# A change to a kernel

A Trainium2 kernel in Tile. Each change is traced through the code before it is run; then its result is given, and at the end why.

## The inputs

From the reference program:

~~~python
D_MODEL = 2048
BATCH = 1
SEQ = 256
DEPTH = 1
DEC_BATCH = 8
DEC_SEQ = 4
PAST_LEN = 2048
PAGE_SIZE = 128
EXPAND = 2
D_MIX = EXPAND * D_MODEL
D_RET = D_MIX // 2
D_RWKV = D_MIX - D_RET
RET_HEADS = 8
RET_HEAD_DIM = D_RET // RET_HEADS
RWKV_HEAD_DIM = 64
RWKV_HEADS = D_RWKV // RWKV_HEAD_DIM
DECAY_LORA = max(32, int(round(1.8 * math.sqrt(D_RWKV) / 32)) * 32)
A_LORA = DECAY_LORA
RET_CHUNK = 128
ROPE_THETA = 10000.0
NORM_EPS = 1e-6
GN_EPS = 1e-5
RWKV_GN_EPS = 64e-5
RET_Q = 0
RET_K = RET_Q + D_RET
RET_V = RET_K + D_RET
RET_G = RET_V + D_RET
RW_R = RET_G + D_RET
RW_K = RW_R + D_RWKV
RW_V = RW_K + D_RWKV
RW_G = RW_V + D_RWKV
RW_WD = RW_G + D_RWKV
RW_AD = RW_WD + DECAY_LORA
N_IN = RW_AD + A_LORA
N_SHIFT = 3 * D_RWKV + DECAY_LORA + A_LORA
kernel_name = 'hymba_retention_rwkv7_adaln_step'
_first_inputs = setup_inputs
_narrow_inputs = setup_inputs
~~~

The reference program's inputs, by name, type and shape:

~~~text
x_prompt: float32 [1, 256, 2048]
x_sample: float32 [8, 4, 2048]
c_prompt: float32 [1, 2048]
c_sample: float32 [8, 2048]
state_ret: float32 [1, 8, 8, 256, 256]
state_rwkv: float32 [1, 8, 32, 64, 64]
state_shift: float32 [1, 8, 2048]
norm_w: float32 [1, 2048]
w_ada: float32 [1, 2048, 6144]
b_ada: float32 [1, 6144]
w_in: float32 [1, 2048, 16576]
mu_shift: float32 [1, 6336]
w0_decay: float32 [1, 2048]
w2_decay: float32 [1, 96, 2048]
a0: float32 [1, 2048]
a2: float32 [1, 96, 2048]
k_k: float32 [1, 2048]
k_a: float32 [1, 2048]
r_k: float32 [1, 32, 64]
ln_x_w: float32 [1, 2048]
ln_x_b: float32 [1, 2048]
w_out: float32 [1, 4096, 2048]
final_norm_w: float32 [2048]
~~~

## The kernel

This version passes the check below. Parts that the changes do not touch are left out, as marked.

~~~python
import math
from contextlib import ExitStack
import numpy as np
import concourse.bass as bass
import concourse.tile as tile
from concourse import mybir
from concourse._compat import with_exitstack
F32 = mybir.dt.float32
F32R = mybir.dt.float32r
AF = mybir.ActivationFunctionType
ALU = mybir.AluOpType
AX = mybir.AxisListType
PSUM = bass.MemoryType.PSUM
P = 128
D = 2048
KT = D // P
TP = 256
NB = 8
TS = 4
NS = NB * TS
NR = TP + NS
C_PREV = 0
C_PR = NB
C_SM = NB + TP
NH = NB + NR
# ... lines 26 to 31 left out
CH = 32
HB = CH // 2
NC = TP // CH
LAMBDA = math.exp(-0.5)
def _consts():
# ... lines 37 to 45 left out
    pos = np.concatenate([np.arange(TP), np.tile(2048 + np.arange(TS), NB)]).astype(np.float32)
# ... lines 47 to 51 left out
    s, t = p[:, None] % CH, np.arange(CH)[None, :]
    same = (s // TS) == (t // TS)
    add("mwkv", np.concatenate([s < t, s <= t, (s < t) & same, (s <= t) & same], axis=1))
# ... lines 55 to 69 left out
    add("eps", np.concatenate([epsp, epss[:, None, :]], axis=1).transpose(0, 2, 1))
# ... lines 71 to 76 left out
    add("hl", np.stack(cols, axis=1))
    add("m16", (p[:, None] % 32) >= 16)
    add("amask", (p[:, None] % 64) < 32)
    add("bmask", (p[:, None] % CH) // TS == np.arange(NB)[None, :])
# ... lines 81 to 84 left out
    return np.concatenate([a for _, a in parts], axis=1), where
# ... lines 86 to 96 left out
):
# ... lines 98 to 100 left out
    MUL, ADD, SUB = ALU.mult, ALU.add, ALU.subtract
# ... lines 102 to 104 left out
    pacc = ctx.enter_context(tc.tile_pool(name="pacc", bufs=3, space=PSUM))
    ptp = ctx.enter_context(tc.tile_pool(name="ptp", bufs=3, space=PSUM))
    pch = ctx.enter_context(tc.tile_pool(name="pch", bufs=2, space=PSUM))
    yp = ctx.enter_context(tc.tile_pool(name="yp", bufs=1))
    mx = ctx.enter_context(tc.tile_pool(name="mx", bufs=1))
    rw_ctx = ctx.enter_context(ExitStack())
    rwp = rw_ctx.enter_context(tc.tile_pool(name="rw", bufs=1))
    hp_ctx = ctx.enter_context(ExitStack())
    hp_ = hp_ctx.enter_context(tc.tile_pool(name="hp", bufs=1, side="right"))
    def tps(name):
# ... lines 115 to 120 stand in the diff
        V.scalar_tensor_tensor(out=out, in0=in0, scalar=scalar, in1=in1, op0=op0, op1=op1)
    def ts(eng, out, in0, s1, s2, op0, op1=None):
        if op1 is None:
            eng.tensor_scalar(out=out, in0=in0, scalar1=s1, scalar2=None, op0=op0)
        else:
            eng.tensor_scalar(out=out, in0=in0, scalar1=s1, scalar2=s2, op0=op0, op1=op1)
    def act(out, in_, func, scale=1.0, bias=0.0):
        S.activation(out=out, in_=in_, func=func, bias=bias, scale=scale)
    c9 = lambda t: t.rearrange("p (c t) -> p c t", t=CH)
    bb = lambda t: t.rearrange("p (b t) -> p b t", t=TS)
    r128 = lambda ap: ap.rearrange("a (n f) -> (a n) f", f=P)
    quad = lambda h, i: slice(64 * h + 32 * i, 64 * h + 32 * i + 32)
    hs2 = [slice(0, 64), slice(64, 128)]
    ha2 = [slice(0, 32), slice(64, 96)]
    cst0 = cp.tile([P, CFIRST], F32, name="cst0")
    cst1 = cp.tile([P, CONSTS.shape[1] - CFIRST], F32, name="cst1")
    def K(name):
        o, n = CW[name]
        return cst0[:, o:o + n] if o < CFIRST else cst1[:, o - CFIRST:o - CFIRST + n]
    idn = K("ident")
# ... lines 141 to 146 left out
    modS = rwp.tile([P, 32, 9], F32, tag="on", name="modS")
# ... lines 148 to 152 left out
    HS = rwp.tile([P, KT, 9], F32, tag="itmp", name="HS")
# ... lines 154 to 164 left out
    def account(eng, cost):
        c = cur[0]
        t = max([clk[eng], clk["PE"]] + [v if e != eng else v - LAT + c.dep for e, v in c.done.items() if eng != "PE"])
        clk[eng] = t + cost
        if eng == "PE":
            recent.append((t, cost * weight[0]))
        c.done[eng] = t + cost + LAT
    def free(ap):
        n = 1
# ... lines 174 to 180 stand in the diff
        small[0] = n < 128
        weight[0] = 0.3 if m <= 64 and kk <= 64 and n <= 64 else 1.0
# ... lines 183 to 192 stand in the diff
            return (free(k["out"]) / 0.96 + 128) * 1e-3
        return (free(k["in_"] if name == "tensor_reduce" else a[1] if name == "bn_stats" else (k["out"] if "out" in k else a[0])) / 0.96 + 62) * 1e-3
    def c_act(name, a, k):
        return (free(k["out"] if "out" in k else a[0]) * 0.94 + 100) * 1e-3
    def c_pool(name, a, k):
        n = free(k["out"] if "out" in k else a[0])
        if k.get("op") == ALU.pow:
            pow_end[0] = max(clk["POOL"], cur[0].ready()) + n * 0.182
        return (n * (182 if k.get("op", k.get("op0")) == ALU.pow else 2.2) + 70) * 1e-3
# ... lines 202 to 210 left out
    V, S = Eng("DVE", nc.vector, c_dve), Eng("ACT", nc.scalar, c_act)
    G, T = Eng("POOL", nc.gpsimd, c_pool), Eng("PE", nc.tensor, c_pe)
# ... lines 213 to 215 left out
    SP = 99
    SPC = 1.2
# ... lines 218 to 224 left out
    def spawn(gen, delay=0):
        active.append([gen, Ctx(), clk["PE"] + 0.7 * delay, None, None])
# ... lines 227 to 234 left out
    PART, CHAIN = "part", "chain"
# ... lines 236 to 263 left out
    def flag(name):
        flags[name] = cur[0].ready()
    def wait(*names):
        while not all(n in flags for n in names):
            yield
        cur[0].done["flag"] = max(flags[n] for n in names)
        yield
    def pace(us=0.7):
        cur[0].done["DMA"] = clk["PE"] + us
        yield
# ... lines 274 to 289 left out
    ADA_TAGS = ("b4", "vkt", "s0b", "s0b", "AR", "BKt", "SC", "BK", "UV", "XR")
    class Block:
        def __init__(self, src, slots, after=None, before=None, is_split=True, width=512):
            self.src, self.slots, self.after = src, slots, ({} if after is None else after)
# ... lines 294 to 296 left out
        def load(self):
            if self.tag is None:
                self.raw = wp.tile([P, 512], F32, tag="raw", name="raw", bufs=RAW)
            else:
                self.raw = mx.tile([P, 1024], F32, tag=self.tag, name="raw", bufs=ADA_TAGS.count(self.tag))
            k = self.src.shape[0] // P
            load(out=self.raw[:, :self.width].rearrange("p (k c) -> p k c", k=k),
                 in_=self.src.rearrange("(k p) c -> p k c", p=P))
            self.there = dma(self.width * 1.43e-3)
        def prep(self, step, slack=False):
# ... lines 307 to 309 left out
            a = slice(0, self.width)
            old, cur[0] = cur[0], Ctx()
            if step == 0:
                self.hi = wp.tile([P, 512], F32R, tag="hi", name="whi", bufs=SPL)
                S.copy(self.hi[:, a], self.raw[:, a])
            else:
                self.lo = wp.tile([P, 512], F32R, tag="lo", name="wlo", bufs=SPL)
                pool = clk["DVE"] > clk["PE"] + VC and pool_free() < clk["PE"] + PB
                tt(G if pool else V, self.lo[:, a], self.raw[:, a], self.hi[:, a].bitcast(F32), SUB)
                self.free = cur[0].ready()
            cur[0] = old
    def wblocks(src, ncol, kgroups, widths, rhs, n, evacs, before=None, spare=None, kc=2, merge=True):
# ... lines 322 to 324 left out
        for ki, k0 in enumerate(kgroups):
            slots, after = [], {}
            blk = Block(src[k0 * P:(k0 + kc) * P], slots, after, before if ki == 0 else None, width=kc * ncol)
# ... lines 328 to 337 left out
            def slot(part, ki=ki):
                for b, k, j, k2, kind in part:
                    w, o = widths[j], sum(widths[:j])
                    first = k == kgroups[0] and kind == 0
                    if first:
                        pool, tag = {"ch": (pch, "ch"), "tp": (ptp, "tp")}.get(spare[j] if spare else "", (pacc, "acc"))
                        accs[j] = pool.tile([P, 512], F32, tag=tag, name="acc2" if spare else "acc")
                    a = slice(k2 * ncol + o, k2 * ncol + o + w)
                    rh, rl = rhs(k)
                    mm(accs[j][:w, :n], (b.lo if kind == 2 else b.hi)[:, a], rl if kind == 1 else rh,
# ... lines 348 to 403 left out
    def ada_blocks(n):
        out, box = [], {}
        per = 4 if n < 16 else 2
        nb = KT // per
        for kb in range(nb):
# ... lines 409 to 413 left out
            def slot(kb=kb, blk=blk):
                k0 = per * kb
                if k0 == 0 or per == 2 and kb % 2 == 0:
                    box["ps"] = tps("adaps")
                ps = box["ps"]
                for k in range(k0, k0 + per):
                    mm(ps[32 * (k % 4):32 * (k % 4) + 32, 0:256], cT[:, 9 * k:9 * k + 32],
# ... lines 421 to 438 left out
        def fin(t):
# ... lines 440 to 444 left out
            src = ps2[:, 0:32].rearrange("p (f i) -> p f i", f=2)[:, :, 0:9]
# ... lines 446 to 455 left out
    c9h = [mx.tile([9, 1024], F32, tag=t, name="c9") for t in ("AR", "BKt")]
# ... lines 457 to 466 left out
    xs, ssr = yf[0:NS, 2 * D:3 * D], yf[0:NB, 3 * D:4 * D]
# ... lines 468 to 486 left out
        th = mx.tile([9, 1024], F32, tag="SC", name="th")
# ... lines 488 to 502 left out
    for i, a in enumerate((xt[0], xt[1], xs)):
        n = a.shape[0]
        for hh, acc in enumerate((st, st2)):
            junk = mx.tile([P, 1024], F32, tag="BK" if hh else "UV", name="junk")
            S.activation(out=junk[:n], in_=a[:, hh * 1024:(hh + 1) * 1024], func=AF.Square, accum_out=acc[:n, i:i + 1])
    tt(G, st, st, st2, ADD)
    ts(G, st, st, 1.0 / D, 1e-6, MUL, ADD)
    tt(G, st, st, nhalf[:, 0:4], ALU.pow)
    for i, a in enumerate((xt[0], xt[1], xs)):
        ts(V, a, a, st[:a.shape[0], i:i + 1], None, MUL)
    ps = tps("pps2")
    T.transpose(ps[:, 0:96], pr2, idn[0:96, 0:96])
# ... lines 515 to 519 left out
    def hnorm(k):
        f = slice(k * P, (k + 1) * P)
        ps = tps("hps")
        T.transpose(ps[:, C_PR:C_PR + P], xt[0][:, f], idn)
        T.transpose(ps[:, C_PR + P:C_PR + 2 * P], xt[1][:, f], idn)
        T.transpose(ps[:, C_SM:C_SM + NS], xs[:, f], idn[0:NS, 0:NS])
        T.transpose(ps[:, 0:NB], ssr[:, f], idn[0:NB, 0:NB])
        hf = rwp.tile([P, NH], F32, tag="wc", name="hf", bufs=2)
        S.copy(hf[:, 0:NB], ps[:, 0:NB])
        ts(V, hf[:, C_PR:C_SM], ps[:, C_PR:C_SM], modS[:, 16 + k, 0:1], modS[:, k, 0:1], MUL, ADD)
        sv = bb(hf[:, C_SM:])
        tt(V, sv, bb(ps[:, C_SM:C_SM + NS]), modS[:, 16 + k, 1:9].unsqueeze(2).to_broadcast([P, NB, TS]), MUL)
        tt(V, sv, sv, modS[:, k, 1:9].unsqueeze(2).to_broadcast([P, NB, TS]), ADD)
        S.copy(Hhi[:, k, :], hf)
        tt(V, Hlo[:, k, :], hf, Hhi[:, k, :].bitcast(F32), SUB)
        G.tensor_copy(HS[:, k, 0:1], hf[:, C_SM - 1:C_SM])
        G.tensor_copy(HS[:, k, 1:9], sv[:, :, TS - 1])
    def h_gen(k):
        yield from wait(("ada", k // 2), ("ada", 8 + k // 2))
        hnorm(k)
        yield
        flag(("h", k))
    def mixed(acc, dst, w, mu, omu):
        act(dst[:w], acc[:w, C_PR:NH], AF.Identity, scale=omu)
# ... lines 544 to 546 left out
        stt(dv[:, :, 0], acc[:w, 0:NB], mu, dv[:, :, 0], MUL, ADD)
    def w_tile(name, tag="wc"):
        return rwp.tile([P, NH], F32, tag=tag, name=name, bufs=2)[:, 0:NR]
    def silu2(dst, ps):
        t = w_tile("sgt")
        act(t, ps, AF.Tanh, scale=0.5)
        act(dst, ps, AF.Copy, scale=0.5)
# ... lines 554 to 557 left out
    def in_group(c0, shift, evacs, before=None, ncol=256, widths=(P, P), spare=None, merge=True):
        return wblocks(w_in[0, :, c0:c0 + ncol], ncol, KG, widths, shift_rhs if shift else plain_rhs,
                       NH if shift else NR, evacs, before, spare, merge=merge)
    def lora_evac(j, acc):
# ... lines 562 to 565 left out
        else:
            flag("lora")
    eps_ = []
    for i in range(2):
        ep = rwp.tile([P, NC, 33], F32, name=f"ep{i}")
        es = rwp.tile([P, NB, 5], F32, name=f"es{i}")
# ... lines 572 to 574 left out
    keep = rwp.tile([P, NR], F32, name="keep")
    V.memset(keep, 1.0)
    V.memset(keep[:, 0:TP:CH], 0.0)
    V.memset(keep[:, TP:NR:TS], 0.0)
    def shift_gen():
        for g in range(4):
            ps = tps("shp")
            for i in range(4):
                T.transpose(ps[0:9, i * P:(i + 1) * P], HS[:, 4 * g + i, :], idn)
            so = mx.tile([9, 512], F32, tag="b4", name="sho")
            S.copy(so, ps[0:9, :])
# ... lines 586 to 589 left out
    def rwkv_blocks(q):
        f0 = 256 * q
        PT = [2 * q, 2 * q + 1]
        B = {"q": q}
# ... lines 594 to 599 left out
        def before():
            if q > 0:
                drain(("bk", q - 1))
            B["w2"] = w2 = rwp.tile([LORA, 2, 256], F32, tag="w2", name="w2")
# ... lines 604 to 606 left out
            B["em"] = rwp.tile([P, 2, NR], F32, tag="em", name="em")
            B["ta"] = rwp.tile([P, 2, NR], F32, tag="ta", name="ta")
            B["dec"] = [rwp.tile([P, 16], F32, tag=f"dec{p}", name="dec", bufs=2) for p in range(2)]
            spawn(lora_gen(), 4)
            spawn(main_gen())
        def load_state():
            spawn(state_gen())
        def state_gen():
            if q > 0:
                yield from wait(("out", q - 1, 0), ("out", q - 1, 1))
            B["s0r"] = []
            for p in range(2):
                s0r = rwp.tile([P, NB, 2, 32], F32, tag=f"s0r{p}", name="s0r")
                for h in range(2):
                    for kh in range(2):
                        for vh in range(2):
                            load(out=s0r[64 * h + 32 * kh:64 * h + 32 * kh + 32, :, vh, :],
# ... lines 624 to 626 left out
                            yield from pace()
                B["s0r"].append(s0r)
            cur[0].done["DMA"] = t
            yield
            flag(("s0r", q))
        def evac(what):
            def f(j, acc):
                if what == "g":
                    silu2(sg[:, j, :], acc[:, :NR])
                else:
                    i = "rkv".index(what)
                    if what != "r" and j == 0:
                        if q > 0:
                            drain(("bps", q - 1))
                        B[what + "w"] = rwp.tile([P, 2, NR], F32, tag=what + "w", name=what + "w")
# ... lines 642 to 644 left out
                if j == 1:
                    flag((what, q))
            return f
        def lora_gen():
# ... lines 649 to 651 left out
            yield from wait("lora")
            if q > 0:
                yield from wait(("bps", q - 1))
            t1s = []
            for p in range(2):
                zps = tps("zps")
                mm(zps[:, 0:NR], w2[:, 0, p * P:(p + 1) * P], twd)
                t1 = w_tile("t1", "wb")
                act(t1, zps[:, 0:NR], AF.Tanh, scale=0.5, bias=w0h(p))
                t1s.append(t1)
                yield
                aps = tps("aps")
                mm(aps[:, 0:NR], w2[:, 1, p * P:(p + 1) * P], tad)
                act(ta[:, p], aps[:, 0:NR], AF.Tanh, scale=0.5, bias=a0h(p))
                yield
            for p in range(2):
# ... lines 668 to 672 left out
                act(ep[:, :, 1:33], c9(la[:, 0:TP]), AF.Exp, scale=-0.5 * LAMBDA)
                act(es[:, :, 1:5], bb(la[:, TP:NR]), AF.Exp, scale=-0.5 * LAMBDA)
                act(em[:, p], la, AF.Exp, scale=0.5 * LAMBDA)
                yield
                V.tensor_copy(B["dec"][p][:, 0:8], ep[:, :, 32])
                V.tensor_copy(B["dec"][p][:, 8:16], es[:, :, 4])
            flag(("la", q))
        def main_gen():
            em, ta = B["em"], B["ta"]
            yield from wait(("k", q))
            kw = B["kw"]
            yield
            if q == 0:
                yield from shift_gen()
            sqs = []
            for p in range(2):
                sq = w_tile("sq", "wa")
                act(sq, kw[:, p], AF.Square, scale=kkc(p))
                sqs.append(sq)
            yield
            yield from head_sum(sqs, lambda p: sqs[p], True)
# ... lines 694 to 697 left out
            yield from wait(("la", q))
            if q > 0:
                yield from wait(("ops", q - 1))
            AR = mx.tile([P, 2, 9, 2, CH], F32, tag="AR", name="AR")
            for p in range(2):
                ep, es = eps_[p]
                stt(AR[:, p, 0:8, 0, :], c9(kkn[p][:, 0:TP]), -1.0, ep[:, :, 0:32], MUL, MUL)
                stt(bb(AR[:, p, 8, 0, :]), bb(kkn[p][:, TP:NR]), -1.0, es[:, :, 0:4], MUL, MUL)
                yield
            kps = []
            for p in range(2):
                kp = w_tile("kp", "wb")
                act(kp, ta[:, p], AF.Identity, scale=kah(p), bias=kaq(p))
# ... lines 711 to 714 left out
            yield from wait(("r", q))
            for p in range(2):
                ep, es = eps_[p]
                tt(V, AR[:, p, 0:8, 1, :], c9(r[:, p, 0:TP]), ep[:, :, 1:33], MUL)
                tt(V, bb(AR[:, p, 8, 1, :]), bb(r[:, p, TP:NR]), es[:, :, 1:5], MUL)
                yield
            BK = mx.tile([P, 2, 9, 2, CH], F32, tag="BK", name="BK")
            for p in range(2):
                stt(BK[:, p, :, 0, :], c9(ta[:, p]), 0.5, c9(em[:, p]), MUL, MUL)
                tt(V, BK[:, p, :, 1, :], c9(kps[p]), c9(em[:, p]), MUL)
                yield
                stt(kps[p], r[:, p], rkc(p), kps[p], MUL, MUL)
            flag(("bk", q))
            BKt = mx.tile([P, 2, 9, 64], F32, tag="BKt", name="BKt")
            SC = mx.tile([P, 2, 9, 64], F32, tag="SC", name="SC")
            UV = mx.tile([P, 2, 9, 64], F32, tag="UV", name="UV")
# ... lines 731 to 781 stand in the diff
            hsh = rwp.tile([P, 2, 9], F32, tag="hsh", name="hsh")
            for p in range(2):
                tq = rwp.tile([P, NR], F32, tag="tq", name="tq")
                V.transpose(tq, src[p])
                V.tensor_reduce(out=hsum[:, p], in_=c9(tq), axis=AX.X, op=ADD)
            for b in range(4):
                V.tensor_copy(hsh[32 * b:32 * b + 32], hsum[32 * (b ^ 1):32 * (b ^ 1) + 32])
            tt(V, hsum, hsum, hsh, ADD)
            if norm:
                ts(V, hsum, hsum, 1e-24, None, ALU.max)
                yield
                tt(G, hsum, hsum, nhalf[:, 0:18].rearrange("p (a c) -> p a c", a=2), ALU.pow)
            yield
            for p in range(2):
                V.transpose(dst(p), hsum[:, p].unsqueeze(2).to_broadcast([P, 9, CH]))
        def bonus_gen(kps):
            vw = B["vw"]
            yield from head_sum(kps, lambda p: yd(p))
            for p in range(2):
                tt(V, yd(p), yd(p), vw[:, p], MUL)
# ... lines 802 to 813 stand in the diff
                yield
            flag(("bkt", q))
        def inv_gen():
            SC = B["SC"]
            cur[0].urgent = False
            zt = B["zt"]
            z = zt[0:32, 0:1024].rearrange("s (t b) -> s t b", b=32)
            xt_ = zt[64:96, 0:1024].rearrange("s (t b) -> s t b", b=32)
            xr_ = zt[0:32, 0:512].rearrange("t (s b) -> t s b", b=32)
            xbf = zt[32:64, 0:1024]
            x3 = xbf.rearrange("b (t s) -> b t s", s=CH)
            diag = zt[32:64].rearrange("b (a r) -> b a r", a=2)[:, :, 0:512].rearrange(
                "b a (t s) -> b a t s", s=CH)[:, :, :, 0:HB]
            itmp = rwp.tile([P, 256], F32, tag="itmp", name="itmp")
            for h in range(2):
                for p in range(2):
                    o = (2 * h + p) * 8
                    S.copy(z[:, :, o:o + 8].rearrange("s t c -> s c t"), SC[64 * h:64 * h + 32, p, 0:8, 0:CH])
# ... lines 832 to 834 left out
            G.memset(x3[:, HB:, 0:HB], 0.0)
            yield
            cur[0].dep = SAME
            for j in range(1, HB - 1):
# ... lines 839 to 841 left out
                tt(V, tv, diag[:, :, j + 1:, j:j + 1].to_broadcast(shape), diag[:, :, j:j + 1, 0:j].to_broadcast(shape), MUL)
# ... lines 843 to 848 left out
            B["WT"] = WT = rwp.tile([P, 2, NC, CH], F32, tag="WT", name="WT")
            MR = rwp.tile([P, 2 * NC, HB], F32, tag="MR", name="MR")
            wv = WT.rearrange("s p c t -> s (p c) t")
            yield
            for h in range(2):
                S.copy(MR[ha2[h]], xr_[:, :, 16 * h:16 * h + 16].rearrange("t s b -> t b s"))
            for h in range(2):
                S.copy(wv[ha2[h]], xt_[:, :, 16 * h:16 * h + 16].rearrange("s t b -> s b t"))
            yield PART
            ps = tps("iva")
            for i in range(2 * NC):
                for a in ha2:
                    mm(ps[a, HB * i:HB * i + HB], SC[a, i // NC, i % NC, 0:CH], MR[a, i, :])
            S.copy(itmp[0:32], ps[0:32, 0:256])
            V.tensor_copy(itmp[64:96], ps[64:96, 0:256])
            yield PART
            ps = tps("ivb")
            for i in range(2 * NC):
                for a in ha2:
                    mm(ps[a.start:a.start + HB, HB * i:HB * i + HB], itmp[a, HB * i:HB * i + HB], wv[a, i, HB:])
            for a in ha2:
                a = slice(a.start, a.start + HB)
                V.tensor_copy(wv[a, :, HB:], ps[a, 0:256].rearrange("s (i t) -> s i t", t=HB))
            yield
            flag(("inv", q))
        def chain_gen():
            AR, BKt, UV, XR, WT, dec = B["AR"], B["BKt"], B["UV"], B["XR"], B["WT"], B["dec"]
            St, SP = [None, None], [None, None]
            cur[0].urgent = False
            chs = [pch.tile([P, 512], F32, tag="ch", name="ch") for p in range(2)]
            yield PART
# ... lines 880 to 898 stand in the diff
                        ts(V, sn, chs[p][:, 128:192], d, None, MUL)
                    else:
                        stt(sn, chs[p][:, 128:192], d, SP[p], MUL, ADD)
                    St[p] = sn
                    if c < NC - 1:
                        sp = rwp.tile([P, 64], F32, tag=f"SP{p}", name=f"SP{p}")
                        ts(V, sp, sn, dec[p][:, c + 1:c + 2], None, MUL)
                        SP[p] = sp
                yield CHAIN
            sos = []
            for p in range(2):
                so = rwp.tile([P, 64], F32, tag=f"SP{p}", name="so")
                V.transpose(so, St[p])
                sos.append(so)
            spawn(so_gen(sos), 3)
            cur[0].urgent = False
        def so_gen(sos):
            for p in range(2):
                for h in range(2):
                    for kh in range(2):
# ... lines 919 to 921 left out
                                  "p (vh k) -> p vh k", k=32))
                        yield from pace()
        def state_out(p, s0r):
            for h in range(2):
                for kh in range(2):
                    for vh in range(2):
                        store(out=rwkv_s[0, :, 2 * PT[p] + h, 32 * vh:32 * vh + 32,
                                         32 * kh:32 * kh + 32].rearrange("b v k -> v b k"),
                              in_=s0r[64 * h + 32 * kh:64 * h + 32 * kh + 32, :, vh, :])
# ... lines 931 to 989 stand in the diff
                    V.bn_stats(bst[:, 9 * p + c], XR[:, p, c, :])
                yield
            mean, dif, var = gst[:, 0], gst[:, 1], gst[:, 2]
            tt(V, mean, bst[:, :, 1], bst[:, :, 4], ADD)
            tt(V, dif, bst[:, :, 1], bst[:, :, 4], SUB)
            tt(V, var, bst[:, :, 2], bst[:, :, 5], ADD)
            tt(V, dif, dif, dif, MUL)
            stt(var, dif, 16.0, var, MUL, ADD)
            ts(V, mean, mean, 0.5, None, MUL)
            yield
            ts(G, var, var, 1.0 / 64, 64e-5, MUL, ADD)
            tt(G, var, var, nhalf[:, 0:18], ALU.pow)
            yield
            for p in range(2):
                tt(V, XR[:, p], XR[:, p], gst[:, 0, 9 * p:9 * p + 9].unsqueeze(2).to_broadcast([P, 9, 64]), SUB)
                yield
            for p in range(2):
                o = XR[:, p]
                tt(V, o, o, gst[:, 2, 9 * p:9 * p + 9].unsqueeze(2).to_broadcast([P, 9, 64]), MUL)
# ... lines 1009 to 1017 stand in the diff
                stt(on, on, lnw(p), yd(p), MUL, ADD)
                stt(yd(p), on, lnb(p), sg[:, p], ADD, MUL)
                yield
            flag(("rw", q))
        out = in_group(C_SHIFT[1] + f0, True, evac("k"), before, merge=q > 0)
        out += in_group(C_SHIFT[0] + f0, True, evac("r"), spare=("acc", "tp") if q == 0 else None, merge=q > 0)
        out += in_group(C_SHIFT[2] + f0, True, evac("v"))
        out += in_group(C_RWG + f0, False, evac("g"), load_state)
        return out
    def rtile(shape, tag, bufs=1, dt=F32):
        return mx.tile(shape, dt, tag=tag, name=tag, bufs=bufs)
    qpt = rtile([P, 2, NB, 32], "qp")
# ... lines 1030 to 1032 left out
    def ret_blocks(h):
        f0 = 256 * h
        B = {}
        halves = {}
        cs, sn = K("cos"), K("sin")
        def rot(i):
            def f(j, acc):
                if j == 0:
                    after_prev("ret")
                    B[i] = rtile([P, 2, NR], f"rot{i}")
                    S.copy(B[i][:, 1], acc[:, :NR])
                    tt(V, B[i][:, 0], B[i][:, 1], cs, MUL)
                    tt(V, B[i][:, 1], B[i][:, 1], sn, MUL)
                else:
# ... lines 1047 to 1049 left out
                    tt(G, B[i][:, 0], B[i][:, 0], t1, SUB)
                    tt(G, B[i][:, 1], B[i][:, 1], t3, ADD)
            return f
        def vev(j, acc):
# ... lines 1054 to 1056 left out
            S.copy(B["v"][:, j], acc[:, :NR])
            if j == 1:
                flag(("rv", h))
        def gev(j, acc):
# ... lines 1061 to 1064 left out
            if j == 1:
                flag(("rg", h))
        def before():
            spawn(mix())
# ... lines 1069 to 1071 left out
        def mix():
            dj, kdc, eps = K("dj"), K("kd"), K("eps")
            djs, kds, hl = K("djs"), K("kds"), K("hl")
            if h > 0:
                yield from wait(("ret", h - 1))
# ... lines 1077 to 1089 left out
            yield from wait(("rv", h))
            q, k, vT = B[0], B[1], B["v"]
            cur[0].urgent = False
            for b2 in range(2):
                for dt in range(2):
                    dst = qpt[:, dt].rearrange("p (g two) c -> p g two c", two=2)[:, :, b2, 4 * b2:4 * b2 + 4]
                    G.tensor_copy(dst, q[:, dt, TP:NR].rearrange("p (g two t) -> p g two t", two=2, t=4)[:, :, b2, :])
            def rep(t, dt):
                return t[:, dt, TP:NR].rearrange("p (b t) -> p b t", t=4).unsqueeze(2).to_broadcast([P, NB, 4, 4])
            kvr = rtile([P, 2, 2, P], "kv4")
            for dt in range(2):
                G.tensor_copy(kvr[:, 0, dt].rearrange("p (b c t) -> p b c t", c=4, t=4), rep(k, dt))
                G.tensor_copy(kvr[:, 1, dt].rearrange("p (b c t) -> p b c t", c=4, t=4), rep(vT, dt))
            yield
            ps = tps("rsc")
            for dt in range(2):
                mm(ps[:, 0:256], k[:, dt, 0:P], q[:, dt, 0:TP], start=(dt == 0), stop=(dt == 1))
            for dt in range(2):
                mm(ps[:, 256:384], k[:, dt, P:TP], q[:, dt, P:TP], start=(dt == 0), stop=(dt == 1))
            for dt in range(2):
                mm(ps[:, 384:416], kvr[:, 0, dt], q[:, dt, TP:NR], start=(dt == 0), stop=(dt == 1))
            sc, sd = rtile([P, 256], "khi"), rtile([P, P], "vhi")
            stt(sc[:, 0:P], ps[:, 0:P], dj[:, h:h + 1], K("caus"), MUL, MUL)
            act(sc[:, P:256], ps[:, P:256], AF.Copy, scale=dj[:, h:h + 1])
            stt(sd, ps[:, 256:384], dj[:, 8 + h:9 + h], K("caus"), MUL, MUL)
            stt(sct[:, :, 0:8], ps[:, 384:416].rearrange("p (g i) -> p g i", i=8), djs[:, h:h + 1],
                K("rets").rearrange("p (g i) -> p g i", i=8), MUL, MUL)
# ... lines 1117 to 1119 left out
            for i, t in enumerate((vT, k)):
                ps = tps("rtp")
                for jt in range(2):
                    for dt in range(2):
                        T.transpose(ps[:, 256 * jt + P * dt:256 * jt + P * dt + P], t[:, dt, jt * P:(jt + 1) * P], idn)
                if i == 0:
                    S.copy(vt.rearrange("p a b -> p (a b)"), ps)
                else:
                    for jt in range(2):
                        act(kt[:, jt], ps[:, 256 * jt:256 * jt + 256], AF.Copy,
                            scale=kdc[:, 8 * jt + h:8 * jt + h + 1])
                yield
            ps = tps("rrp")
            for i in range(2):
                for dt in range(2):
                    T.transpose(ps[:, 256 * i + P * dt:256 * i + P * dt + P], kvr[:, i, dt], idn)
            kf = rtile([P, 256], "kf")
            vf = rtile([P, 256], "vf")
            act(kf, ps[:, 0:256], AF.Copy, scale=kds[:, h:h + 1])
            S.copy(vf, ps[:, 256:512])
            yield
            on = [q[:, 0, 0:256], q[:, 1, 0:256], k[:, 0, 0:256]]
            stats, mv, rs = rtile([P, 3, 6], "stats"), rtile([P, 3, 2], "mv"), rtile([P, 3, 2], "rs")
            def norm1(*ii):
                for i in ii:
                    V.bn_stats(stats[:, i], on[i])
                    V.bn_aggr(mv[:, i], stats[:, i])
                yield
                a, n = slice(ii[0], ii[-1] + 1), len(ii)
                tt(G, rs[:, a, 0], mv[:, a, 1], eps[:, 3 * h + ii[0]:3 * h + ii[0] + n], ADD)
                tt(G, rs[:, a, 0], rs[:, a, 0], nhalf[:, 0:n], ALU.pow)
                for i in ii:
                    ts(G, rs[:, i, 1:2], mv[:, i, 0:1], rs[:, i, 0:1], -1.0, MUL, MUL)
            def norm2(i):
                act(on[i], on[i], AF.Identity, scale=rs[:, i, 0:1], bias=rs[:, i, 1:2])
            yield
            for i in range(2):
                ps = tps("rop")
                if i == 0:
                    mm(ps[:, 0:256], sc[:, 0:P], vt[:, 0])
                else:
                    mm(ps[:, 0:256], sc[:, P:256], vt[:, 0], start=True, stop=False)
                    mm(ps[:, 0:256], sd, vt[:, 1], start=False, stop=True)
                S.copy(on[i], ps[:, 0:256])
                yield
            yield from norm1(0, 1)
            so = rtile([P, 2, 256], "vT")
            for dt in range(2):
                ps = tps("rst")
                for jt in range(2):
                    mm(ps[:, 0:256], kt[:, jt, dt * P:(dt + 1) * P], vt[:, jt], start=(jt == 0), stop=(jt == 1))
                S.copy(so[:, dt], ps[:, 0:256])
# ... lines 1172 to 1179 left out
            S.copy(khi, kf)
            S.copy(vhi, vf)
            act(kf, kf, AF.Copy, scale=hl[:, 0:1])
            store(out=ret_p[0, 0, h].rearrange("(dt d) e -> d dt e", d=P), in_=so)
            flag(("reto", h))
            yield
            stt(k4, khi.bitcast(F32), hl[:, 1:2], kf, MUL, ADD)
            for b2 in range(2):
                t = kf if b2 == 0 else rtile([P, 256], "khi")
                act(t, vf, AF.Copy, scale=hl[:, 2 + 2 * b2:3 + 2 * b2])
# ... lines 1190 to 1192 left out
            gs = [slice(32 * g, 32 * g + 32) for g in range(4)]
            for r in range(2):
# ... lines 1195 to 1197 left out
                yield PART
                cps = tps("rcr")
                for dt in range(2):
                    for g in range(4):
                        mm(cps[gs[g], 0:256], qpt[:, dt, 2 * g + r], S0[2 * r + g // 2][:, g % 2, dt],
                           start=(dt == 0), stop=(r == 1 and dt == 1))
                if r == 0:
                    for g in range(4):
                        mm(cps[gs[g], 0:256], sct[:, g], vf, start=False, stop=True)
                    S.copy(on[2], cps[:, 0:256])
                else:
                    tt(V, on[2], cps[:, 0:256], on[2], ADD)
                for x in range(2):
                    s0 = S0[2 * r + x]
                    ups = [tps("ups") for gi in range(2)]
                    for dt in range(2):
                        for gi in range(2):
                            mm(ups[gi][:, 256 * dt:256 * dt + 256], k4[gs[2 * x + gi], dt * P:(dt + 1) * P],
                               v4[gs[2 * x + gi], r])
                    for gi in range(2):
                        stt(s0[:, gi], s0[:, gi], GAM[h] ** TS, ups[gi].rearrange("p (d e) -> p d e", d=2), MUL, ADD)
                    yield PART if x == 0 else None
                    for gi in range(2):
                        store(out=ret_s[0, 4 * x + 2 * gi + r, h].rearrange("(dt d) e -> d dt e", d=P), in_=s0[:, gi])
                    t = dma(1.46)
                    if r == 0:
                        spawn(next_s0(2 + x, t))
                    if r == 1 and x == 0:
                        yield from norm1(2)
            norm2(2)
            flag(("rcn", h))
            yield
            yield from wait(("rg", h), ("rw", h))
            sg = B["g"]
            for et in range(2):
                ps = tps("ryt")
                for i in range(3):
                    T.transpose(ps[:, i * P:(i + 1) * P], on[i][:, et * P:(et + 1) * P], idn)
# ... lines 1236 to 1241 left out
            flag(("ret", h))
        return (in_group(f0, False, rot(0), before) + in_group(2048 + f0, False, rot(1)) +
                in_group(4096 + f0, False, vev) + in_group(6144 + f0, False, gev))
    lora = in_group(C_LORA, True, lora_evac, ncol=2 * LORA, widths=(LORA, LORA), spare=("ch", "ch"), merge=False)
# ... lines 1246 to 1278 left out
    def first_split():
        yield from wait(("bkt", 7))
        pair = mx.tile([P, 2, 2, NR], F32R, tag="BK", name="ypair")
# ... lines 1282 to 1304 left out
    def split_gen():
        cur[0].urgent = True
        for i in range(1, 16):
            if i == 9:
                yield from wait(("rw", 7))
                rw_ctx.close()
                out_pool(9, 7)
            if korder[i] == 14:
                yield from wait(("ret", 7))
# ... lines 1314 to 1319 left out
    xv = [yf[:, 0:D], yf[:, D:2 * D], yf[0:NS, 2 * D:3 * D]]
# ... lines 1321 to 1333 left out
    def out_gen2(o, yt):
        f = slice(o * P, (o + 1) * P)
        yield from wait("xv")
# ... lines 1337 to 1352 left out
    def out_group(o0, n, kg, kc, before=None):
        return wblocks(w_out[0, :, o0 * P:(o0 + n) * P], n * P, kg, (P,) * n, y_rhs, NR, out_evac(o0), before, kc=kc)
    ob = out_group(0, 2, korder, 2, out_before)
    for b, k0 in zip(ob, korder):
        old = b.before
        b.before = (lambda old=old, k0=k0: (old() if old else None, drain(("ys", k0))))
# ... lines 1359 to 1361 left out
    per = 2
# ... lines 1363 to 1372 left out
    V.tensor_reduce(out=rr, in_=sst, op=ALU.add, axis=AX.X)
# ... lines 1374 to 1406 left out
~~~

## The check

Each version is built for the chip and then run in the instruction-level simulator with its race detector on. The run must end, and the outputs must be finite and agree with the reference within bounds. A version can fail by a data race, a semaphore race, a deadlock, NaN or inf, wrong values, a read of memory that it has not written, or a refusal by the build. The simulator fills memory that was never written with NaN and refuses most reads of bytes that still belong to an earlier tile. Tile gives a tile its slot at its first write; tiles of one tag take their slots in the order in which the code first writes them, while other ready work may be reordered; a deadlock over slots is found when the kernel is built. The race detector takes semaphore waits and drains, with what follows from them, as order. Queue order serves between TensorE's matmuls and transposes, except in the row-tile case below; on another engine it does not order a compute instruction's write after an earlier compute instruction's read, whatever the distance. It also counts as data races, when nothing orders them, two engines on one PSUM bank and 32-partition quadrant, reads included; two matmuls from different row tiles of one tiling mode into one bank and quadrant; and two Pool instructions in which different Q7 cores both read or both write the same 16 partitions, the cores being counted from each operand's start partition. A wait on an engine's compute instruction covers its earlier compute instructions. Most reads of SBUF or PSUM bytes last written under another tensor's name are refused, padding included.

## Change 1, to the kernel above

~~~diff
--- before.py
+++ after.py
@@ -115,6 +115,10 @@
         return ptp.tile([P, 512], F32, tag="tp", name=name)
     def mm(out, lhsT, rhs, start=True, stop=True):
         T.matmul(out, lhsT, rhs, start=start, stop=stop)
+    def mm4(out, lhsT, rhs):
+        four[0] = True
+        T.matmul(out, lhsT, rhs, start=True, stop=True)
+        four[0] = False
     def tt(eng, out, in0, in1, op):
         eng.tensor_tensor(out=out, in0=in0, in1=in1, op=op)
     def stt(out, in0, scalar, in1, op0, op1):
@@ -174,7 +178,7 @@
         for d in ap.shape[1:]:
             n *= d
         return n
-    small, weight = [False], [1.0]
+    small, weight, four = [False], [1.0], [False]
     def c_pe(name, a, k):
         n, m, kk = free(a[0]), a[0].shape[0], a[1].shape[0]
         switch = 0.08 if small[0] and n >= 256 else 0.0
@@ -183,10 +187,11 @@
         if m == 32 and n == 256 and kk == P:
             return 0.12 + switch
         passes, cyc = (1, 2) if name == "transpose" else (2, 2) if a[2].dtype == F32 else (1, 1)
+        par = 0.55 if four[0] else 1.0
         if m <= 64 and kk <= 64 and n == 512:
-            return passes * 0.215
+            return par * passes * 0.215
         if m <= 64 and kk <= 64 and n <= 64:
-            return passes * (n * cyc / 2.4e3 + m / 2.4e3) / 2 + (0.02 if kk == 32 else 0.005 if passes == 2 else 0)
+            return par * passes * (n * cyc / 2.4e3 + m / 2.4e3) / 2 + (0.02 if kk == 32 else 0.005 if passes == 2 else 0)
         return passes * (max(n * cyc / 2.4e3, m * 0.00084) + 0.0025) + switch
     def c_dve(name, a, k):
         if name == "scalar_tensor_tensor" and not isinstance(k["scalar"], float):
@@ -731,51 +736,59 @@
             B.update(AR=AR, BKt=BKt, SC=SC, UV=UV)
             mk = K("mwkv")
             flat = lambda t: t.rearrange("p a t -> p (a t)")
-            for p in range(2):
-                yield PART
-                for c0, c1, m0 in ((0, 8, 0), (8, 9, 64)):
-                    scp = tps("scp")
-                    for c in range(c0, c1):
-                        for h in hs2:
-                            mm(scp[h, 64 * (c - c0):64 * (c - c0) + 64], flat(BK[h, p, c]), flat(AR[h, p, c]))
-                    n = c1 - c0
-                    tt(V, SC[:, p, c0:c1, :], scp[:, 0:64 * n].rearrange("p (c t) -> p c t", t=64),
-                       mk[:, m0:m0 + 64].unsqueeze(1).to_broadcast([P, n, 64]), MUL)
-                yield from pace(SPC)
+            yield PART
+            scps, sc8 = [pch.tile([P, 512], F32, tag="ch", name="scp") for p in range(2)], tps("scp")
+            for c in range(9):
+                for p in range(2):
+                    for h in range(2):
+                        o = hs2[h ^ p]
+                        t = scps[p][o, 64 * c:64 * c + 64] if c < 8 else sc8[o, 64 * p:64 * p + 64]
+                        mm4(t, flat(BK[hs2[h], p, c]), flat(AR[hs2[h], p, c]))
+            for p in range(2):
+                tt(V, SC[:, p, 0:8, :], scps[p].rearrange("p (c t) -> p c t", t=64),
+                   mk[:, 0:64].unsqueeze(1).to_broadcast([P, 8, 64]), MUL)
+            tt(V, SC[:, :, 8, :], sc8[:, 0:128].rearrange("p (a t) -> p a t", t=64),
+               mk[:, 64:128].unsqueeze(1).to_broadcast([P, 2, 64]), MUL)
+            yield from pace(SPC)
             B["zt"] = mx.tile([P, 1056], F32, tag="b4", name="zt")
             spawn(inv_gen(), 1)
             spawn(turn_gen(BK, BKt))
             yield from wait(("v", q))
             spawn(bonus_gen(kps))
             vw = B["vw"]
-            for p in range(2):
-                V.transpose(UV[:, p, :, 32:64], c9(vw[:, p, :]))
-                yield
-                for h in range(2):
-                    S.copy(UV[quad(h, 1), p, :, 0:32], UV[quad(h, 0), p, :, 32:64])
+            yield from wait(("turn", q))
+            V.transpose(UV[:, 0, :, 32:64], c9(vw[:, 0, :]))
+            yield
+            for h in range(2):
+                S.copy(UV[quad(h, 1), 0, :, 0:32], UV[quad(h, 0), 0, :, 32:64])
+            yield
+            tq = rwp.tile([P, NR], F32, tag="tq", name="tq")
+            V.transpose(tq, vw[:, 1])
+            yield
+            for h in range(2):
+                for i in range(2):
+                    S.copy(UV[quad(1 - h, 1), 1, :, 32 * i:32 * i + 32], c9(tq)[quad(h, i)])
                 yield
             if q > 0:
                 yield from wait(("xr", q - 1))
             XR = mx.tile([P, 2, 9, 64], F32, tag="XR", name="XR")
             B["XR"] = XR
-            for p in range(2):
-                yield PART
-                for c0, c1 in ((0, 8), (8, 9)):
-                    avp = tps("avp")
-                    for c in range(c0, c1):
-                        for h in hs2:
-                            v = slice(h.start + 32, h.stop)
-                            mm(avp[h, 64 * (c - c0):64 * (c - c0) + 64], SC[v, p, c, :], UV[v, p, c, :])
-                    act(XR[:, p, c0:c1, :].rearrange("p c k -> p (c k)"), avp[:, 0:64 * (c1 - c0)], AF.Copy,
-                        scale=K("amask"))
-                yield from pace(SPC)
+            yield PART
+            avps, av8 = [pch.tile([P, 512], F32, tag="ch", name="avp") for p in range(2)], tps("avp")
+            for p in range(2):
+                for c in range(9):
+                    for h in hs2:
+                        v = slice(h.start + 32, h.stop)
+                        t = avps[p][h, 64 * c:64 * c + 64] if c < 8 else av8[h, 64 * p:64 * p + 64]
+                        mm(t, SC[v, p, c, :], UV[v, p, c, :])
+            for p in range(2):
+                act(XR[:, p, 0:8, :].rearrange("p c k -> p (c k)"), avps[p], AF.Copy, scale=K("amask"))
+            act(XR[:, :, 8, :], av8[:, 0:128].rearrange("p (a k) -> p a k", a=2), AF.Copy, scale=K("amask"))
+            yield from pace(SPC)
             yield from wait(("inv", q), ("bkt", q))
-            B["s0"] = mx.tile([P, 2, NB, 64], F32, tag="b4", name="s0")
-            B["xs"] = rwp.tile([P, 2, 64], F32, tag="MR", name="xs")
-            for p in range(2):
-                spawn(sample_gen(p), 2 + p)
+            spawn(sample_gen(), 2)
             yield from chain_gen()
-            yield from wait(("smp", q, 0), ("smp", q, 1), ("bps", q))
+            yield from wait(("smp", q), ("bps", q))
             yield from out_gen()
         def head_sum(src, dst, norm=False):
             hsum = rwp.tile([P, 2, 9], F32, tag="hsum", name="hsum")
@@ -802,12 +815,21 @@
                 yield
             flag(("bps", q))
         def turn_gen(BK, BKt):
+            T2 = B["UV"][:, 1]
             for a in range(2):
-                V.transpose(BKt[:, :, :, 32 * a:32 * a + 32], BK[:, :, :, a, :])
+                s = slice(32 * a, 32 * a + 32)
+                V.transpose(T2[:, :, s], BK[:, 1, :, a, :])
+                V.transpose(BKt[:, 0, :, s], BK[:, 0, :, a, :])
                 yield
             for h in range(2):
-                low, high = BKt[quad(h, 0), :, :, 32:64], BKt[quad(h, 1), :, :, 0:32]
-                sw = B["zt"][96:128, 0:576].rearrange("t (p c k) -> t p c k", p=2, c=9)
+                for i in range(2):
+                    for a in range(2):
+                        S.copy(BKt[quad(1 - h, a), 1, :, 32 * i:32 * i + 32], T2[quad(h, i), :, 32 * a:32 * a + 32])
+                    yield
+            flag(("turn", q))
+            for h in range(2):
+                low, high = BKt[quad(h, 0), 0, :, 32:64], BKt[quad(h, 1), 0, :, 0:32]
+                sw = c9(B["zt"][96:128, 0:288])
                 S.copy(sw, low)
                 S.copy(low, high)
                 S.copy(high, sw)
@@ -880,19 +902,22 @@
             for c in range(NC):
                 if c > 0:
                     for p in range(2):
-                        for h in hs2:
-                            mm(chs[p][h, 0:64], AR[h, p, c].rearrange("p a t -> p (a t)"), St[p][h, :])
+                        for h in range(2):
+                            mm4(chs[p][hs2[h ^ p], 0:64], AR[hs2[h], p, c].rearrange("p a t -> p (a t)"), St[p][hs2[h], :])
+                    for p in range(2):
                         tt(V, XR[:, p, c, :], chs[p][:, 0:64], XR[:, p, c, :], ADD)
                     yield CHAIN
                 for p in range(2):
                     for a in ha2:
-                        mm(chs[p][a, 64:128], WT[a, p, c, :], XR[a, p, c, :])
-                    S.copy(UV[0:32, p, c, :], chs[p][0:32, 64:128])
-                    V.tensor_copy(UV[64:96, p, c, :], chs[p][64:96, 64:128])
+                        mm4(chs[p][a.start + 32 * p:a.stop + 32 * p, 64:128], WT[a, p, c, :], XR[a, p, c, :])
+                for p in range(2):
+                    S.copy(UV[0:32, p, c, :], chs[p][32 * p:32 * p + 32, 64:128])
+                    V.tensor_copy(UV[64:96, p, c, :], chs[p][64 + 32 * p:96 + 32 * p, 64:128])
                 yield CHAIN
                 for p in range(2):
-                    for h in hs2:
-                        mm(chs[p][h, 128:192], BKt[h, p, c, :], UV[h, p, c, :])
+                    for h in range(2):
+                        mm4(chs[p][hs2[h ^ p], 128:192], BKt[hs2[h], p, c, :], UV[hs2[h], p, c, :])
+                for p in range(2):
                     sn = rwp.tile([P, 64], F32, tag=f"S{p}", name=f"S{p}", bufs=2)
                     d = dec[p][:, c:c + 1]
                     if c == 0:
@@ -931,59 +956,76 @@
                         dma(0.19)
                         yield from pace()
             flag(("out", q, p))
-        def sample_gen(p):
+        def sample_gen():
             AR, BKt, SC, UV, XR, dec = B["AR"], B["BKt"], B["SC"], B["UV"], B["XR"], B["dec"]
             yield from wait(("s0r", q), ("bkt", q))
             bm = K("bmask").unsqueeze(2).to_broadcast([P, NB, 64])
             fl = lambda t: t.rearrange("p b v -> p (b v)")
-            s0r = B["s0r"][p]
-            s0, xs_, uvm = B["s0"][:, p], B["xs"][:, p], s0r.rearrange("p b v k -> p b (v k)")
-            V.transpose(fl(s0), s0r.rearrange("p b v k -> p (b v k)"))
+            ob = lambda t: t.rearrange("p (b v) -> p b v", b=NB)
+            s0s = mx.tile([P, 2, NB, 64], F32, tag="b4", name="s0")
+            xs_ = rwp.tile([P, 2, 64], F32, tag="MR", name="xs")
+            uvm = [t.rearrange("p b v k -> p b (v k)") for t in B["s0r"]]
+            dcs = [dec[p][:, 8:16].unsqueeze(2).to_broadcast([P, NB, 64]) for p in range(2)]
+            for p in range(2):
+                V.transpose(fl(s0s[:, p]), fl(uvm[p]))
+                yield
             yield PART
-            xps = tps("xps")
-            for h in hs2:
-                mm(xps[h], AR[h, p, 8].rearrange("p a t -> p (a t)"), fl(s0)[h])
-            tt(V, uvm, xps.rearrange("p (b v) -> p b v", b=NB), bm, MUL)
-            V.tensor_reduce(out=xs_, in_=uvm.rearrange("p b v -> p v b"), axis=AX.X, op=ADD)
-            tt(V, XR[:, p, 8, :], XR[:, p, 8, :], xs_, ADD)
-            tt(V, s0, s0, dec[p][:, 8:16].unsqueeze(2).to_broadcast([P, NB, 64]), MUL)
+            xps = [tps("xps") for p in range(2)]
+            for p in range(2):
+                for h in range(2):
+                    mm4(xps[p][hs2[h ^ p]], AR[hs2[h], p, 8].rearrange("p a t -> p (a t)"), fl(s0s[:, p])[hs2[h]])
+            for p in range(2):
+                tt(V, uvm[p], ob(xps[p]), bm, MUL)
+            yield
+            for p in range(2):
+                V.tensor_reduce(out=xs_[:, p], in_=uvm[p].rearrange("p b v -> p v b"), axis=AX.X, op=ADD)
+                yield
+            tt(V, XR[:, :, 8, :], XR[:, :, 8, :], xs_, ADD)
             yield PART
             for it in range(3):
                 ups = tps("ups")
                 src = XR if it == 0 else UV
+                for p in range(2):
+                    for a in ha2:
+                        mm(ups[a, 64 * p:64 * p + 64], SC[a, p, 8, 0:CH], src[a, p, 8, :])
                 for a in ha2:
-                    mm(ups[a, 0:64], SC[a, p, 8, 0:CH], src[a, p, 8, :])
-                for a in ha2:
-                    tt(V, UV[a, p, 8, :], ups[a, 0:64], XR[a, p, 8, :], ADD)
+                    tt(V, UV[a, :, 8, :], ups[a, 0:128].rearrange("p (c v) -> p c v", c=2), XR[a, :, 8, :], ADD)
                 yield PART if it < 2 else None
-            tt(G, uvm, UV[:, p, 8, :].unsqueeze(1).to_broadcast([P, NB, 64]), bm, MUL)
+            for p in range(2):
+                tt(G, uvm[p], UV[:, p, 8, :].unsqueeze(1).to_broadcast([P, NB, 64]), bm, MUL)
+                tt(V, s0s[:, p], s0s[:, p], dcs[p], MUL)
+                yield
             yield PART
-            sps = tps("sps")
-            for h in hs2:
-                mm(sps[h], BKt[h, p, 8, :], fl(uvm)[h])
-            tt(V, uvm, sps.rearrange("p (b v) -> p b v", b=NB),
-               dec[p][:, 8:16].unsqueeze(2).to_broadcast([P, NB, 64]), MUL)
-            yield
-            tt(V, fl(s0), fl(s0), fl(uvm), ADD)
-            yield
-            V.transpose(s0r.rearrange("p b v k -> p (b v k)"), fl(s0))
-            yield
-            spawn(state_out(p, s0r))
-            flag(("smp", q, p))
+            sps = [tps("sps") for p in range(2)]
+            for p in range(2):
+                for h in range(2):
+                    mm4(sps[p][hs2[h ^ p]], BKt[hs2[h], p, 8, :], fl(uvm[p])[hs2[h]])
+            for p in range(2):
+                tt(V, uvm[p], ob(sps[p]), dcs[p], MUL)
+            yield
+            for p in range(2):
+                tt(V, s0s[:, p], s0s[:, p], uvm[p], ADD)
+                yield
+                V.transpose(fl(uvm[p]), fl(s0s[:, p]))
+                yield
+                spawn(state_out(p, B["s0r"][p]))
+            flag(("smp", q))
         def out_gen():
             SC, UV, XR = B["SC"], B["UV"], B["XR"]
             bst = rwp.tile([P, 18, 6], F32, tag="bst", name="bst")
             gst = rwp.tile([P, 3, 18], F32, tag="gst", name="gst")
-            for p in range(2):
-                yield PART
-                for c0, c1 in ((0, 8), (8, 9)):
-                    ops = tps("ops")
-                    for c in range(c0, c1):
-                        for h in hs2:
-                            mm(ops[h, 64 * (c - c0):64 * (c - c0) + 64], SC[h, p, c, :], UV[h, p, c, :])
-                    xv = XR[:, p, c0:c1, :].rearrange("p c k -> p (c k)")
-                    tt(V, xv, ops[:, 0:64 * (c1 - c0)], xv, ADD)
-                yield from pace(SPC)
+            yield PART
+            ops, op8 = [pch.tile([P, 512], F32, tag="ch", name="ops") for p in range(2)], tps("ops")
+            for p in range(2):
+                for c in range(9):
+                    for h in hs2:
+                        t = ops[p][h, 64 * c:64 * c + 64] if c < 8 else op8[h, 64 * p:64 * p + 64]
+                        mm(t, SC[h, p, c, :], UV[h, p, c, :])
+            for p in range(2):
+                xv = XR[:, p, 0:8, :].rearrange("p c k -> p (c k)")
+                tt(V, xv, ops[p], xv, ADD)
+            tt(V, XR[:, :, 8, :], op8[:, 0:128].rearrange("p (a k) -> p a k", a=2), XR[:, :, 8, :], ADD)
+            yield from pace(SPC)
             flag(("ops", q))
             for p in range(2):
                 for c in range(9):
@@ -1009,9 +1051,13 @@
                 on = rwp.tile([P, NR], F32, tag="on", name="on")
                 yield
                 for h in range(2):
-                    S.copy(o[quad(h, 0), :, 32:64], o[quad(h, 1), :, 0:32])
-                yield
-                V.transpose(c9(on), o[:, :, 32:64])
+                    S.copy(o[quad(h, 0), :, 32 - 32 * p:64 - 32 * p], o[quad(h ^ p, 1), :, 0:32])
+                yield
+                if p == 1:
+                    for h in range(2):
+                        S.copy(o[quad(h, 1), :, 0:32], o[quad(1 - h, 1), :, 32:64])
+                    yield
+                V.transpose(c9(on), o[:, :, 32 - 32 * p:64 - 32 * p])
                 yield
                 if p == 1:
                     flag(("xr", q))
~~~

### Trace

1. Hunks in order.
- `mm4`: a matmul with `start=True, stop=True` and a cost flag `four`; the `c_pe` hunks add the factor `par` (cost model only).
- Scores: `scps` from `pch` tag "ch" (bufs=2), `sc8` from `ptp` tag "tp"; output half `hs2[h ^ p]`, operands on `hs2[h]`; SC for p=1 has its heads swapped.
- UV fill: waits on ("turn", q); p=1 goes through `tq` with `quad(1 - h, 1)`.
- AV: `avps` ("ch"), `av8` ("tp"); one `sample_gen`; `s0`, `xs` allocations move into it.
- `turn_gen`: `UV[:, 1]` as scratch `T2`; BKt p=1 built by copies.
- `chain_gen`: outputs on `hs2[h ^ p]` and on `a.start + 32 * p`.
- `sample_gen`: both p merged; `xps`, `sps` two "tp" tiles each; `ups` shared by both p.
- `out_gen`: `ops` ("ch"), `op8` ("tp"); final quadrant copies for p=1.

2. The rule. The check counts two matmuls from different row tiles of one tiling mode into one bank and one quadrant as a race, and queue order does not serve across row tiles. The Trainium skill, "PSUM — Partial Sum Buffer", states the same and defines a quadrant as 32 partitions. The row tile comes from where `lhsT`/`rhs` start in SBUF.

3. Scores into `scps[p]`. For each p the map is fixed: p=0, rows 0:64 write partitions 0:64 and rows 64:128 write 64:128; p=1, rows 0:64 write 64:128 and rows 64:128 write 0:64. Each bank and quadrant of `scps[p]` sees one row tile over c=0..7, columns 0..511. The two tiles are different banks. Closed.

4. Scores into `sc8`, c=8. `t = ... sc8[o, 64 * p:64 * p + 64]`, `o = hs2[h ^ p]`, operands `BK[hs2[h], p, c]`, `AR[hs2[h], p, c]`.
- p=0, h=0: rows 0:64, partitions 0:64, columns 0:64.
- p=0, h=1: rows 64:128, partitions 64:128, columns 0:64.
- p=1, h=0: rows 0:64, partitions 64:128, columns 64:128.
- p=1, h=1: rows 64:128, partitions 0:64, columns 64:128.

Does one quadrant of the single bank `sc8` receive two row tiles? Quadrants 2 and 3 are written by row tile 64 (second matmul) and next by row tile 0 (third). Quadrants 0 and 1 are written by row tile 0 (first) and row tile 64 (fourth). All four have K=64, M=64, the same tiling mode. Is there a wait between them? No other engine's instruction on `sc8` lies between them; the reader `tt(V, SC[:, :, 8, :], sc8[:, 0:128]...)` follows all four. The columns are disjoint, and two TensorE instructions get queue order only under Tile. The waits these matmuls need for their operands are on BK and AR writers on VectorE, which all precede the loop and do not follow from the earlier matmul. The old code gave each p its own `scp` tile with `scp[h, ...]` and `BK[h, ...]` on the same half, so each quadrant had one row tile; that separation is gone. This is a data race in the check's sense, at q=0 and every later q.

5. AV matmuls. `av8[h, 64 * p:...]` with `v = slice(h.start + 32, h.stop)`: rows 32:64 always write partitions 0:64, rows 96:128 always write 64:128, for both p. One row tile per quadrant; `avps[p]` likewise. No conflict here.

6. `chain_gen`, bank `chs[p]`. Stage 1 and stage 3 (K=64): for p=1 rows 0:64 write 64:128 in both, rows 64:128 write 0:64. Stage 2 (K=32): p=1, rows 0:32 write 32:64, rows 64:96 write 96:128. Between stages stand the VectorE add into `XR` and the copies into `UV`, on whose results the next matmul waits, so the stages are ordered. `S.copy` reads quadrant 1 and `V.tensor_copy` quadrant 3 for p=1, quadrants 0 and 2 for p=0: different quadrants.

7. `sample_gen` banks. `xps[p]` and `sps[p]` are one tile per p, each quadrant with one row tile. `ups[a, 64 * p:...]` with `SC[a, ...]`: row tile equals output partition for both p. With `start=True, stop=True` the second p's start clears bits only, the first p's data stay, and nothing accumulates. `op8[h, ...]` with `SC[h]`, `UV[h]` has the same shape of argument and holds.

8. Layout of p=1. SC, XR and UV hold head h on half 1-h. UV: `V.transpose(tq, vw[:, 1])` puts block (h, i) as [t, v]; the copy to `quad(1 - h, 1)`, columns 32i, gives the V rows of head h on the swapped half, both i. BKt: `T2[quad(h, i), c, a]` is [t, k in block i]; it goes to `quad(1 - h, a)`, columns 32i. Stage 3 multiplies `BKt[hs2[h]]` (head 1-h for p=1) and writes `hs2[h ^ 1]`, the head's own half, matching `dec[p]` and `St[p][hs2[h]]`. Stage 1 reads AR and St on the own half and writes the swapped half, matching XR. Consistent.

9. Final copies, p=1. Target columns 0:32. First loop: `o[quad(h,0), 32-32:64-32]` would be columns 0:32 from `o[quad(h^1,1), 0:32]`, the y rows of head h, v 0:32. Second loop: `o[quad(h,1), 0:32]` from `o[quad(1-h,1), 32:64]`. Sources of the second loop are columns 32:64, untouched; its targets were read by the first loop, and Tile tracks that write after read. Values agree.

10. `T2` scratch. Both transposes write all 128 partitions, columns 0:64, before the copies read; the UV fill waits on ("turn", q), so its writes are traced after those reads. `UV[quad(1-h, 0), 1]` keeps scratch data until stage 2 or the `ups` loop overwrites it; the AV matmul reads only rows 32:64 and 96:128. `sw` is 288 of 1056 columns, written before it is read.

11. Slots. Tag "ch" has two slots and now serves lora accumulators, `scps`, `avps`, `chs`, `ops` in turn. Within one q each pair is read out before the next pair is written. Across q, `scps` follow `wait(("ops", q - 1))`, so `chs` and `ops` of q-1 are finished. "tp" has three slots; `xps` and `sps` take two with readers traced at once. `s0` on "b4" is now first written after ("inv", q) and ("bkt", q), when `zt` is done; the size 1024 floats is unchanged. The scheduler lines that handle PART are left out, so interleaving with other "tp" users is not traced. No cycle shows in the printed lines.

12. Weighing. The only fault found is step 4: row tiles 0 and 64 write the same quadrants of the one `sc8` bank back to back with queue order only. It does not depend on the schedule, unless the two writes happen to be separated by a wait that follows from the first, which the printed lines do not provide. It is met at q=0, before any value check. A slot deadlock at build would come earlier but step 11 shows none. The forecast is a data race on PSUM bank `sc8`.

Verdict before the run: it fails with a data race (chance of passing: 7 in 100).

### Result

The version failed with a data race.

~~~text
PsumBankConflict: PSUM bank conflict (core 0): PE WRITE(scp_1946) and the earlier PE WRITE(scp_1946) both use PSUM bank 3, partitions 64-95, and nothing orders them: the earlier instruction is PE instruction #942 and engine PE is only synchronized with PE instructions through #872. PSUM collision: two Tensor Engine matmuls from different row tiles (stationary operands at SBUF partitions 64 and 0, tiling mode 64x64) write the same PSUM bank quadrant (partitions 64-127 and 64-127) without ordering. The PE array runs different row tiles of one tiling mode concurrently; on trn2 this is NRT error 1004 (PSUM_COLLISION) at 4 or more fp32 columns per matmul and silently wrong sums at 1-2 columns.
Prior Instruction I-1980 :  PE Matmult out=[dt.float32@scp_1946_set+32768:[[512, 64], [1, 64]]] in=[dt.float32@AR_1744_set+74240:[[1152, 64], [1, 64]], dt.float32@BK_1853_set+74240:[[1152, 64], [1, 64]]] start_tensor_calc=True stop_tensor_calc=True tile_size=(64, 64) tile_position=(64, 64) 
Current Instruction I-1981 :  PE Matmult out=[dt.float32@scp_1946_set+32832:[[512, 64], [1, 64]]] in=[dt.float32@AR_1744_set+1088:[[1152, 64], [1, 64]], dt.float32@BK_1853_set+1088:[[1152, 64], [1, 64]]] start_tensor_calc=True stop_tensor_calc=True tile_size=(64, 64) tile_position=(0, 64) 
~~~

## Trying a fix

Step 4 of the trace found this fault. Prior I-1980 at +32768 is p=0, h=1, row tile 64; current I-1981 at +32832 is p=1, h=0, row tile 0. Both write partitions 64 to 127 of `sc8`. A repair needs one bank per p.

~~~diff
--- before.py
+++ after.py
@@ -738,16 +738,17 @@
             flat = lambda t: t.rearrange("p a t -> p (a t)")
             yield PART
-            scps, sc8 = [pch.tile([P, 512], F32, tag="ch", name="scp") for p in range(2)], tps("scp")
+            scps = [pch.tile([P, 512], F32, tag="ch", name="scp") for p in range(2)]
+            sc8 = [tps("scp") for p in range(2)]
             for c in range(9):
                 for p in range(2):
                     for h in range(2):
                         o = hs2[h ^ p]
-                        t = scps[p][o, 64 * c:64 * c + 64] if c < 8 else sc8[o, 64 * p:64 * p + 64]
+                        t = scps[p][o, 64 * c:64 * c + 64] if c < 8 else sc8[p][o, 0:64]
                         mm4(t, flat(BK[hs2[h], p, c]), flat(AR[hs2[h], p, c]))
             for p in range(2):
                 tt(V, SC[:, p, 0:8, :], scps[p].rearrange("p (c t) -> p c t", t=64),
                    mk[:, 0:64].unsqueeze(1).to_broadcast([P, 8, 64]), MUL)
-            tt(V, SC[:, :, 8, :], sc8[:, 0:128].rearrange("p (a t) -> p a t", t=64),
-               mk[:, 64:128].unsqueeze(1).to_broadcast([P, 2, 64]), MUL)
+            for p in range(2):
+                tt(V, SC[:, p, 8, :], sc8[p][:, 0:64], mk[:, 64:128], MUL)
             yield from pace(SPC)
             B["zt"] = mx.tile([P, 1056], F32, tag="b4", name="zt")
~~~

With one `sc8` tile per p, each quadrant of each bank receives a single row tile, as in `scps`. The other swapped outputs, `xps`, `sps` and `chs`, are already separate per p, and the stages of `chs` are parted by reads. The new risk is a second of the three "tp" slots at once, beside an accumulator that q=0 keeps there; both tiles are written and read without a yield, so three suffice. A hidden layout fault in p=1 remains the larger doubt. Chance of passing: 82 in 100.

The patched version passed the check.

The pass confirms that no row-tile conflict is left on `sc8`, and that one more "tp" tile builds without a slot deadlock; the patched version was not run on a chip. The "tp" accumulator that the try names belongs to the `r` group of q=0, and the scores come after `wait(("r", q))`, whose flag its evacuation sets, so it does not stand beside the two `sc8` tiles. The patch cures the fault. It gives up the shared `sc8` bank and the single VectorE read of both p, and keeps the interleaved `mm4` order and the swapped halves. "A repair needs one bank per p" is too strong: a wait that orders the row tiles would also serve.

## Why change 1 failed

The deciding rule stands in the Trainium skill, "PSUM — Partial Sum Buffer": matmuls from different row tiles of one tiling mode must not write one bank and quadrant unordered, even at disjoint columns. Before the change, output and operands used the same `h`, so each quadrant had one row tile. On a chip the harm comes when the two overlap: the page reports error 1004 at four or more fp32 columns per matmul, and these write 64.

The trace in hindsight. Step 4 decided it, and its claim holds: in `sc8` each half is written from both row tiles with queue order only.

Step 11 rested on left-out scheduler lines for PART. The first message comes from a run, so the build had found no slot deadlock, and the patched version passed with one more "tp" tile. The swapped layout of p=1, traced in steps 8 to 10, gave correct values there. No second fault showed.

To carry over. When a change moves a matmul's output half away from its operand half (`hs2[h ^ p]` against `hs2[h]`), list for each PSUM tile and quadrant the operand start partitions that write it. A tile shared by both p then receives two row tiles in each quadrant, and disjoint columns do not separate them. In one tiling mode that is a fault unless a wait or an explicit drain orders the writes.
